# A change to a kernel

A Trainium2 kernel in Tile for eight cores. Each change is traced through the code before it is run; then its result is given, and at the end why.

## The inputs

From the reference program:

~~~python
D_MODEL = 1024
BATCH = 1
SEQ = 2048
DEPTH = 1
CTX_LEN = 256
GRID_W = 64
HG_HEADS = 8
HG_HEAD_DIM = 128
HG_WIDTH = HG_HEADS * HG_HEAD_DIM
CONV_GROUPS = 8
CONV_WIDTH = 1024
CONV_K = 3
MIX_WIDTH = HG_WIDTH + CONV_WIDTH
HG_COLS = 5 * HG_WIDTH
CONV_COLS = 4 * CONV_WIDTH
IN_COLS = HG_COLS + CONV_COLS
CHUNK = 64
EPS = 1e-6
kernel_name = 'hymba_hgrn2_shortconv_prefix_dit'
_drawn_inputs = setup_float32
def setup_float32(seed: int = 0) -> dict:
    key = jax.random.key(0)
    ks = jax.random.split(key, 13)
    f32 = jnp.float32
    x = jax.random.normal(ks[0], (BATCH, SEQ, D_MODEL), f32)
    c = jax.random.normal(ks[1], (BATCH, D_MODEL), f32)
    ctx = jax.random.normal(ks[2], (BATCH, CTX_LEN, D_MODEL), f32)
    c_ctx = jax.random.normal(ks[3], (D_MODEL,), f32)
    norm_w = 1.0 + 0.02 * jax.random.normal(ks[4], (DEPTH, D_MODEL), f32)
    w_ada = 0.5 * D_MODEL ** -0.5 * jax.random.normal(ks[5], (DEPTH, D_MODEL, 3 * D_MODEL), f32)
    b_ada = 0.02 * jax.random.normal(ks[6], (DEPTH, 3 * D_MODEL), f32)
    w_in = D_MODEL ** -0.5 * jax.random.normal(ks[7], (DEPTH, D_MODEL, IN_COLS), f32)
    hg_lb_logits = 0.1 * jax.random.normal(ks[8], (2, DEPTH + 1, HG_WIDTH), f32)
    hg_onorm_w = 1.0 + 0.02 * jax.random.normal(ks[9], (DEPTH, HG_HEAD_DIM), f32)
    conv_w = CONV_K ** -0.5 * jax.random.normal(ks[10], (DEPTH, CONV_K, CONV_WIDTH), f32)
    w_out = MIX_WIDTH ** -0.5 * jax.random.normal(ks[11], (DEPTH, MIX_WIDTH, D_MODEL), f32)
    final_norm_w = 1.0 + 0.02 * jax.random.normal(ks[12], (D_MODEL,), f32)
    return {'x': x, 'c': c, 'ctx': ctx, 'c_ctx': c_ctx, 'norm_w': norm_w, 'w_ada': w_ada,
            'b_ada': b_ada, 'w_in': w_in, 'hg_lb_logits': hg_lb_logits, 'hg_onorm_w': hg_onorm_w,
            'conv_w': conv_w, 'w_out': w_out, 'final_norm_w': final_norm_w}
def setup_float32(seed=0):
    import zlib
    import numpy as np
    out = dict(_drawn_inputs(seed))
    spreads = {}
    factors = {'ctx': 64.0,
     'c_ctx': 64.0,
     'norm_w': 6.53,
     'b_ada': 2.905,
     'hg_lb_logits': 33.684,
     'hg_onorm_w': 64.0,
     'final_norm_w': 8.357}
    for name, (base, spread) in spreads.items():
        noise = np.random.default_rng([zlib.crc32(name.encode()), seed]).standard_normal(out[name].shape)
        drawn = base * np.exp(spread * noise) if base else spread * noise
        out[name] = __import__('jax').numpy.asarray(drawn.astype(out[name].dtype))
    for name, factor in factors.items():
        out[name] = (out[name] * factor).astype(out[name].dtype)
    return out
def setup_inputs():
    return {k: jnp.asarray(v).astype(jnp.bfloat16) for k, v in setup_float32(0).items()}
~~~

## The kernel

This version passes the check below. Parts that the changes do not touch are left out, as marked.

~~~python
from concourse import mybir
import concourse.bass as bass
from concourse.masks import make_identity
from concourse.libnrt import (
    PhysicalAddress,
    get_dma_mask_from_physical,
    logical_to_physical_core_id,
)
BF = mybir.dt.bfloat16
F32 = mybir.dt.float32
I32 = mybir.dt.int32
U16 = mybir.dt.uint16
A = mybir.AluOpType
AF = mybir.ActivationFunctionType
EPS = 1e-6
MESH = ("core_a", "core_b", "hbm")
GROUPS = [list(range(8))]
def input_shard_spec():
    return {
        "w_ada": (None, None, MESH),
        "b_ada": (None, MESH),
        "hg_lb_logits": (None, None, MESH),
        "conv_w": (None, None, MESH),
    }
def kernel(tc, ins, outs):
    nc = tc.nc
    out = outs[0]
    V, G, S, PE, SY = nc.vector, nc.gpsimd, nc.scalar, nc.tensor, nc.sync
    pid = SY.partition_id()
# ... lines 30 to 33 left out
    ):
        def bank(tag, name, dt=F32, n=512):
            return pp.tile([128, n], dt, name=name, tag=tag)
        S.preload_act_table_set("silu_and_others")
        crow = cst.tile([16, 128], BF, name="crow")
        brow = cst.tile([11, 128], BF, name="brow")
        rows = cst.tile([8, 128], BF, name="rows")
        xo = [cst.tile([128, 1024], BF, name=f"xo{h}", tag=f"xo{h}") for h in range(2)]
        xc = cst.tile([32, 1024], BF, name="xc", tag="xc")
        def load_x(h):
            for gg in range(2):
                SY.dma_start(out=xo[h][64 * gg:64 * gg + 64, :],
                             in_=ins["x"][0, bass.ds(pid * 64 + 512 * (2 * h + gg), 64), :])
        wada = cst.tile([128, 8, 384], BF, name="wada", tag="ycv0")
        wav = ins["w_ada"][0].rearrange("(k p) c -> p k c", p=128)
        S.dma_start(out=wada[:, 0:4], in_=wav[:, 0:4])
        load_x(0)
        SY.dma_start(out=wada[:, 4:8], in_=wav[:, 4:8])
        load_x(1)
        G.dma_start(out=crow[0:8, :], in_=ins["c"][0].rearrange("(k p) -> k p", p=128))
        G.dma_start(out=crow[8:16, :], in_=ins["c_ctx"][:].rearrange("(k p) -> k p", p=128))
        G.dma_start(out=brow[3:11, :], in_=ins["norm_w"][0].rearrange("(k p) -> k p", p=128))
        G.dma_start(out=brow[0:3, :], in_=ins["b_ada"][0].rearrange("(k p) -> k p", p=128))
        W = [cst.tile([128, 8, 128], BF, name=f"W{j}", tag=f"W{j}") for j in range(9)]
        wv = ins["w_in"][0].rearrange("(k p) (j c) -> p j k c", p=128, j=9)
        wo = [None] + [cst.tile([128, 4, 1024], BF, name=f"wo{q_}") for q_ in range(1, 4)]
        wos = cst.tile([128, 4, 4, 128], BF, name="wos", tag="ycv0")
        woc = ins["w_out"][0].rearrange("(q k p) c -> p q k c", p=128, k=4)
        def load_w(j, after=None, k0=0):
            if after is not None:
                V.tensor_copy(out=W[j][0:1, k0, 0:1], in_=after)
            return SY.dma_start(out=W[j][:, k0:], in_=wv[:, j, k0:, bass.ds(pid * 128, 128)])
        load_w(2)
        load_w(3)
        SY.dma_start(out=rows[0:4, :], in_=ins["hg_lb_logits"][:, :, :].rearrange("a b p -> (a b) p"))
        SY.dma_start(out=rows[4:7, :], in_=ins["conv_w"][0])
        SY.dma_start(out=rows[7:8, :], in_=ins["hg_onorm_w"][:, :])
        ident = cst.tile([128, 128], BF, name="ident")
        make_identity(nc, ident[:])
        ones = cst.tile([128, 128], BF, name="ones")
        V.memset(ones[:], 1.0)
        mhalf = cst.tile([128, 4], F32, name="mhalf")
        V.memset(mhalf[:], -0.5)
        eps1 = cst.tile([128, 1], F32, name="eps1")
        V.memset(eps1[:], EPS)
        ip = cst.tile([128, 32], I32, name="ip")
        it = cst.tile([128, 32], I32, name="it")
# ... lines 81 to 86 left out
        def keep_warm(n, rhs):
            for _ in range(n):
                PE.matmul(warm[:, 0:rhs.shape[-1]], lhsT=ones[:], rhs=rhs, start=True, stop=True)
        ssq = cst.tile([128, 3, 2], F32, name="ssq")
        rr = cst.tile([128, 3], F32, name="rr")
        junk = cst.tile([128, 1024], BF, name="junk", tag="X0")
        hs = [cst.tile([128, 8, 2, 64], BF, name=f"hs{h}", tag=f"hs{h}") for h in range(2)] + [cst.tile([128, 8, 32], BF, name="hs2")]
        hT = [cst.tile([128, 8, 512 if g < 4 else 256], BF, name=f"hT{g}", tag=f"hT{g}") for g in range(5)]
        ada = cst.tile([128, 8, 6], F32, name="ada")
        cols = cst.tile([128, 43], F32, name="cols")
        ada1 = cst.tile([128, 3, 2], F32, name="ada1")
        sc = cst.tile([128, 2, 8], BF, name="sc")
        xs = xo + [xc]
        def sumsq(h):
            n, x = (128, xo[h]) if h < 2 else (32, xc)
            w = 512 if h == 0 else 1024
            S.activation(out=junk[0:n, 0:w], in_=x[:, 0:w], func=AF.Square, scale=1.0 / 32, accum_out=ssq[0:n, h, 0:1])
            if h:
                return
            V.scalar_tensor_tensor(out=junk[0:n, 512:1024], in0=x[:, 512:1024], scalar=1.0 / 1024, in1=x[:, 512:1024],
                                   op0=A.mult, op1=A.mult, accum_out=ssq[0:n, h, 1:2])
        def rsq(h):
            n = 128 if h < 2 else 32
            sl = slice(h, h + 1)
            G.tensor_scalar(out=rr[0:n, sl], in0=ssq[0:n, h, 0:1], scalar1=ssq[0:n, h, 1:2] if h == 0 else 0.0,
                            scalar2=EPS, op0=A.add, op1=A.add)
            G.tensor_tensor(out=rr[0:n, sl], in0=rr[0:n, sl], in1=mhalf[0:n, 0:1], op=A.pow)
        def spread(h):
            n = 128 if h < 2 else 32
            dg = dgs[h] = wk.tile([128, 128], BF, name="dg", tag="dg", bufs=2)
            V.tensor_scalar(out=dg[0:n, 0:n], in0=ident[0:n, 0:n], scalar1=rr[0:n, h:h + 1], scalar2=None, op0=A.mult)
# ... lines 118 to 135 left out
        def share(g):
            src = hs[g // 2][:, :, g % 2, :] if g < 4 else hs[2][:]
            if g < 2:
                return [cc.remote_dma_broadcast_einops(hT[g][:, 4 * i:4 * i + 4], src[:, 4 * i:4 * i + 4],
                                                       remote_sem=cc.sems[(g, 9 + g)[i]], repeat="R p k t -> S p k (R t)")
                        for i in range(2)]
            return cc.remote_dma_broadcast_einops(hT[g][:], src, remote_sem=cc.sems[g], repeat="R p k t -> S p k (R t)")
        def arrive(g, inc):
            if g < 2:
                for i in range(2):
                    cc.wait_inc(cc.sems[(g, 9 + g)[i]], inc[i], acquire=[hT[g][:, 4 * i:4 * i + 4]])
            else:
                cc.wait_inc(cc.sems[g], inc, acquire=[hT[g][:]])
        def modulate(g):
            v = 0 if g < 4 else 1
            for k in range(8):
                x = hT[g][:, k]
                if g == 0 and k > 6:
                    S.activation(out=x, in_=x, func=AF.Identity, scale=gs[:, v, k:k + 1], bias=sh[:, v, k:k + 1])
                else:
                    (G if g == 4 else V).tensor_scalar(out=x, in0=x, scalar1=gs[:, v, k:k + 1], scalar2=sh[:, v, k:k + 1],
                                    op0=A.mult, op1=A.add)
        acc = tc.collective(replica_groups=GROUPS, shared_outs=[ada[:]] + [t[:] for t in hT + wo[1:]], sems=11)
        cc = acc.__enter__()
        pc0 = bank("tp", "pc0", BF, 1024)
        PE.transpose(pc0[:, 0:16], crow[:, :], ident[0:16, 0:16])
        sumsq(0)
        S.activation(out=sc[:].rearrange("p a k -> p (a k)"), in_=pc0[:, 0:16], func=AF.Silu)
# ... lines 164 to 169 left out
        pcb = bank("lv", "pcb", BF, 1024)
        PE.transpose(pcb[:, 0:11], brow[:, :], ident[0:11, 0:11])
        spread(0)
        V.tensor_copy(out=cols[:, 32:43], in_=pcb[:, 0:11])
        V.tensor_tensor(out=ada1[:], in0=pada[:, 0:6].rearrange("p (b v) -> p b v", b=3),
                        in1=cols[:, 32:35].unsqueeze(2).broadcast_to([128, 3, 2]), op=A.add)
        inc = cc.remote_dma_broadcast_einops(
            ada[:], ada1[:].rearrange("p b v -> p (b v)"), remote_sem=cc.sems[5], repeat="R p f -> S p R f")
        sumsq(1)
        rsq(1)
        normalise(0)
        i0 = share(0)
        V.tensor_copy(out=xc[0:1, 0:1], in_=hs[0][0:1, 7, 0, 0:1])
        SY.dma_start(out=xc[:], in_=ins["ctx"][0, bass.ds(pid * 32, 32), :])
        spread(1)
        normalise(1)
        cc.wait_inc(cc.sems[5], inc, acquire=[ada[:]])
        adav = ada[:].rearrange("p r (b v) -> p v (r b)", v=2)
        gs = cst.tile([128, 2, 8], F32, name="gs")
        sh = cst.tile([128, 2, 8], F32, name="sh")
        for v in range(2):
            V.scalar_tensor_tensor(out=gs[:, v, :], in0=adav[:, v, 8:16], scalar=1.0,
                                   in1=cols[:, 35:43], op0=A.add, op1=A.mult)
            V.tensor_copy(out=sh[:, v, :], in_=adav[:, v, 0:8])
        keep_warm(2, xo[0][:, 0:512])
        i1, i2 = share(1), share(2)
        arrive(0, i0)
        modulate(0)
        load_w(0, hs[1][0:1, 7, 0, 0:1])
        pcol = bank("lv", "pcol", BF, 1024)
        PE.transpose(pcol[:, 0:8], rows[:, :], ident[0:8, 0:8])
        V.tensor_copy(out=cols[:, 24:32], in_=pcol[:, 0:8])
        fa = cst.tile([128, 2], F32, name="fa")
        fb = cst.tile([128, 2], F32, name="fb")
        dl = cst.tile([128, 2], F32, name="dl")
        lg = cols[:, 24:28].rearrange("p (a b) -> p a b", b=2)
        V.tensor_tensor(out=dl[:], in0=lg[:, :, 0], in1=lg[:, :, 1], op=A.subtract)
        S.activation(out=dl[:], in_=dl[:], func=AF.Tanh, scale=0.5)
        V.tensor_scalar(out=fb[:], in0=dl[:], scalar1=-0.25, scalar2=0.25, op0=A.mult, op1=A.add)
        V.tensor_scalar(out=fa[:], in0=dl[:], scalar1=0.25, scalar2=0.75, op0=A.mult, op1=A.add)
        i3 = share(3)
        load_w(1, hT[0][0:1, 0, 0:1])
        arrive(1, i1)
        modulate(1)
        V.tensor_scalar(out=ip[:], in0=ip[:], scalar1=31, scalar2=None, op0=A.bitwise_and)
        V.tensor_tensor(out=ip[:], in0=ip[:], in1=it[:], op=A.bitwise_xor)
        masks = cst.tile([128, 5, 32], U16, name="masks")
# ... lines 217 to 219 left out
        for j in (4, 7, 5, 8, 6):
            wl = load_w(j, hT[1][0:1, 0, 0:1])
        V.tensor_copy(out=wos[0:1, 0, 0, 0:1], in_=hT[1][0:1, 0, 0:1])
        for q_ in range(4):
            SY.dma_start(out=wos[:, q_], in_=woc[:, q_, :, bass.ds(pid * 128, 128)])
        fnw = {n: cst.tile([128, 1024 // n], BF, name=f"fnw{n}") for n in (2, 4)}
        with tc.issue_after(wl.ins):
            for n in (2, 4):
                for c in range(n):
                    SY.dma_start(out=fnw[n][128 // n * c:128 // n * (c + 1), :],
                                 in_=ins["final_norm_w"][1024 // n * c:1024 // n * (c + 1)].unsqueeze(0).broadcast_to([128 // n, 1024 // n]))
        gcol = cst.tile([128, 1], F32, name="gcol")
        res = {}
        xr1 = cst.tile([128, 1024], BF, name="xr1", tag="xo1")
        xr = [xr1[:, 0:512], xr1[:, 512:1024], cst.tile([128, 512], BF, name="xr2", tag="hs0")]
        with tc.issue_after(wl.ins):
            for i, p in enumerate(((2, None), (3, None), (0, 0), (0, 1))):
                nt = 2 if p[1] is None else 4
                m, w = 128 // nt, 1024 // nt
                res[p] = xr[i][:, 0:w] if i < 2 else xr[2][:, 256 * (i - 2):256 * (i - 1)]
                for c in range(nt):
                    SY.dma_start(out=res[p][m * c:m * c + m, :],
                                 in_=ins["x"][0, bass.ds(pid * 64 + 512 * p[0] + m * (p[1] or 0), m), w * c:w * c + w])
        SY.dma_start(out=gcol[:], in_=ada[:].rearrange("p r f -> p (r f)")[:, bass.ds(pid * 2 + 32, 1)])
        NCH = (8, 8, 2)
        th, T, T16, K, Q, q, VT = [], [], [], [], [], [], []
        KA = cst.tile([128, 2, 2, 128, 8], BF, name="KA", tag="KA")
        QA = cst.tile([128, 2, 2, 128, 8], BF, name="QA", tag="QA")
        for h in range(3):
            n = NCH[h]
            T.append([cst.tile([128, 2, 128 >> l, n], F32, name=f"T{h}{l}", tag=f"T{n}_{l}", bufs=2 if l == 7 else 1) for l in range(8)])
            th.append([T[h][0][:, d] for d in range(2)])
            T16.append([cst.tile([128, 2, 128 >> l, n], BF, name=f"Tb{h}{l}", tag=f"Tb{n}_{l}") for l in range(7)])
            K.append(KA[:, h] if h < 2 else cst.tile([128, 2, 128, n], BF, name="K2"))
            VT.append(cst.tile([128, n, 128], BF, name=f"VT{h}"))
            if h < 2:
                Q.append(QA[:, h])
                q.append(cst.tile([128, 128, n], BF, name=f"q{h}", tag="q", bufs=2))
        def place(g):
            return (g // 2, 4 * (g % 2), 4) if g < 4 else (2, 0, 2)
        pend, ready, turn = [], [], [0]
        def block(name, steps, evac):
            turn[0] ^= 1
            tag = ("pj", "cj")[turn[0]]
            while sum(t == tag for t, _, _ in pend) > 1:
                flush(1)
            ps = bank(tag, name)
            for u in steps(ps):
                u()
                yield
            pend.append((tag, name, lambda: evac(ps)))
        def flush(n=None):
            for _ in range(len(pend) if n is None else n):
                _, name, ev = pend.pop(0)
                ev()
                ready.append(name)
        def cols_of(j, g):
            n = 512 if g < 4 else 256
            def steps(ps):
                return [lambda k=k: PE.matmul(ps[:, 0:n], lhsT=W[j][:, k, :], rhs=hT[g][:, k, :],
                                              start=(k == 0), stop=(k == 7)) for k in range(8)]
            return steps
        def zblock(g, d):
            h, c0, n = place(g)
            def evac(ps):
                f = th[h][d][:, :, c0:c0 + n]
                S.activation(out=f.rearrange("p t c -> p c t"),
                             in_=ps[:, 0:128 * n].rearrange("p (c t) -> p c t", t=128), func=AF.Tanh, scale=0.5)
                S.activation(out=f, in_=f, func=AF.Identity, scale=fb[:, d:d + 1], bias=fa[:, d:d + 1])
            return block(f"z{g}{d}", cols_of(2 + d, g), evac)
        def qblock(g):
            h, c0, n = place(g)
            def evac(ps):
                S.activation(out=q[h][:, :, c0:c0 + n].rearrange("p t c -> p c t"),
                             in_=ps[:].rearrange("p (c t) -> p c t", t=128), func=AF.Copy)
            return block(f"q{g}", cols_of(0, g), evac)
        def vblock(g):
            h, c0, n = place(g)
            def steps(ps):
                def unit(i, k0):
                    for k in range(k0, k0 + 4):
                        PE.matmul(ps[:, i * 128:(i + 1) * 128], lhsT=hT[g][:, k, 128 * i:128 * i + 128],
                                  rhs=W[1][:, k, :], start=(k == 0), stop=(k == 7))
                return [lambda i=i, k0=k0: unit(i, k0) for i in range(n) for k0 in (0, 4)]
            def evac(ps):
                S.activation(out=VT[h][:, c0:c0 + n, :].rearrange("p c v -> p (c v)"), in_=ps[:, 0:128 * n], func=AF.Copy)
            return block(f"v{g}", steps, evac)
        def kprep(h):
            for d in range(2):
                V.tensor_scalar(out=K[h][:, d], in0=th[h][d], scalar1=-1.0, scalar2=1.0, op0=A.mult, op1=A.add)
        def tree(h, eng=None):
            for l in range(7):
                src = T[h][l][:].rearrange("p d (b e) c -> p (d b) e c", e=2)
                G.tensor_tensor(out=T[h][l + 1][:].rearrange("p d b c -> p (d b) c"),
                                in0=src[:, :, 0, :], in1=src[:, :, 1, :], op=A.mult)
                if eng is not None and l < 6:
                    eng.tensor_copy(out=T16[h][l + 1][:], in_=T[h][l + 1][:])
        def cast(h, l):
            if l > 6:
                return
            S.activation(out=T16[h][l][:], in_=T[h][l][:], func=AF.Copy)
        def scale_blocks(h, l, arr, d, e):
            n, c = NCH[h], 1 << l
            x = arr[:, :, :, :].rearrange("p m (b e i) c -> p m b e i c", e=2, i=c)
            t = T16[h][l][:].rearrange("p d (b e) c -> p d b e c", e=2)
            dT, dA = d
            nb = 64 >> l
            a = x[:, dA, :, e]
            return V.tensor_tensor(out=a, in0=a,
                            in1=t[:, dT, :, 1 - e, :].unsqueeze(2).broadcast_to([128, nb, c, n]), op=A.mult)
        def update_k(h, l):
            scale_blocks(h, l, K[h], (0, 0), 0)
            scale_blocks(h, l, K[h], (1, 1), 1)
        def update_q(h, l):
            scale_blocks(h, l, Q[h], (0, 1), 1)
            scale_blocks(h, l, Q[h], (1, 0), 0)
        def interleaved(arr, l, j, ch):
            c = 1 << l
            full = arr[:]
            pstride = full.ap[0][0]
            off = full.offset + (32 * j) * 8 + ch
            return bass.AP(full.tensor, off, [[pstride, 128], [2 * c * 8, 16 // c], [128 * 8 + c * 8, 2], [8, c]])
        def merged(arr, l):
            c = 1 << l
            full = arr[:]
            x = cst.tile([128, 8, 128], BF, name="X", tag=f"X{l % 2}")
            S.activation(
                out=x[:].rearrange("p c (b e i) -> p c b e i", e=2, i=c), func=AF.Copy,
                in_=bass.AP(full.tensor, full.offset,
                            [[full.ap[0][0], 128], [1, 8], [2 * c * 8, 64 // c], [128 * 8 + c * 8, 2], [8, c]]))
            return x
        At = []
        def intra(h, nfs):
            At.append(cst.tile([128, 8, 128], BF, name=f"At{h}"))
            at = At[h]
            D = wk.tile([128, 8, 32], BF, name="D", tag="D", bufs=2)
            kd = cst.tile([128, 8, 128], BF, name="kd", tag="xc")
# ... lines 357 to 372 left out
            for l in range(5):
# ... lines 374 to 381 left out
                for ch in range(8):
                    for j in range(4):
                        PE.matmul(ps[32 * j:32 * j + 32, 32 * ch:32 * ch + 32], lhsT=x[:, ch, 32 * j:32 * j + 32],
                                  rhs=interleaved(Q[h], l, j, ch), start=True, stop=True, tile_position=(0, 32 * j))
                V.copy_predicated(out=D[:], mask=masks[:, l, :].unsqueeze(1).broadcast_to([128, 8, 32]),
                                  data=ps[:, 0:256].rearrange("p (c t) -> p c t", t=32))
                update_q(h, l)
# ... lines 389 to 396 left out
            for ch in range(8):
                for j in range(4):
                    b = slice(32 * j, 32 * j + 32)
                    o = slice(32 * (j ^ 1), 32 * (j ^ 1) + 32)
                    PE.matmul(ps[b, 32 * ch:32 * ch + 32], lhsT=x[:, ch, b], rhs=Q[h][:, (j & 1) ^ 1, o, ch],
                              start=True, stop=True, tile_position=(0, 32 * j))
            for j in range(4):
                b = slice(32 * j, 32 * j + 32)
# ... lines 405 to 413 left out
            for ch in range(8):
                for j in range(4):
# ... lines 416 to 418 left out
                    PE.matmul(ps[b, 64 * ch:64 * ch + 64], lhsT=x[:, ch, b], rhs=Q[h][:, 1 - e, o, ch],
                              start=True, stop=True, tile_position=(0, 32 * j))
            for e in range(2):
                b = slice(64 * e, 64 * e + 64)
# ... lines 423 to 427 left out
        KT = [cst.tile([128, 2, n, 128], BF, name=f"KT{h}", tag=f"KT{n}", bufs=1 if n == 2 else 2) for h, n in enumerate(NCH)]
        def ktrans(h):
            n = NCH[h]
            for d in range(2):
                ps = bank("tp", f"kt{h}{d}", BF, 1024)
                for ch in range(n):
                    PE.transpose(ps[:, ch * 128:(ch + 1) * 128], K[h][:, d, :, ch], ident[:])
                o = KT[h][:, d].rearrange("p c k -> p (c k)")
                if d == 0:
                    S.activation(out=o, in_=ps[:, 0:128 * n], func=AF.Copy)
                else:
                    V.tensor_copy(out=o, in_=ps[:, 0:128 * n])
        St = [[cst.tile([128, 8, 128], BF, name=f"St{d}{h}") for h in range(2)] for d in range(2)]
        sctx = cst.tile([128, 2, 128], BF, name="sctx")
        def state(d, c):
            return St[d][c // 8][:, c % 8, :]
        h_done = [False]
        def ubank(d, chunks):
            ps = bank(("tp", "lv" if h_done[0] else "tp")[d], f"u{d}c{chunks[0]}")
            for i, c in enumerate(chunks):
                if c == (15, 0)[d]:
                    continue
                h, ch = (2, c - 16) if c >= 16 else (c // 8, c % 8)
                PE.matmul(ps[:, 128 * i:128 * i + 128], lhsT=KT[h][:, d, ch, :], rhs=VT[h][:, ch, :], start=True, stop=True)
            return ps
        def decay(d, c):
            h, ch = (2, c - 16) if c >= 16 else (c // 8, c % 8)
            return T[h][7][:, d, 0, ch:ch + 1]
        def ctx_states():
            for d in range(2):
                order = ((16, 17), (17, 16))[d]
                ps = ubank(d, order)
                V.tensor_copy(out=sctx[:, d, :], in_=ps[:, 0:128])
                V.scalar_tensor_tensor(out=state(d, 0 if d == 0 else 15), in0=sctx[:, d, :], scalar=decay(d, order[1]),
                                       in1=ps[:, 128:256], op0=A.mult, op1=A.add)
        def chain(plan):
            banks = [ubank(d, ch) for d, ch in plan]
            for i in range(4):
                for (d, ch), ps in zip(plan, banks):
                    c = ch[i]
                    nx = c + 1 if d == 0 else c - 1
                    if 0 <= nx <= 15:
                        V.scalar_tensor_tensor(out=state(d, nx), in0=state(d, c), scalar=decay(d, c),
                                               in1=ps[:, 128 * i:128 * i + 128], op0=A.mult, op1=A.add)
        yhg = [cst.tile([128, 8, 64], BF, name=f"yhg{g}") for g in range(4)]
        ycv = [cst.tile([128, 8, 64], BF, name=f"ycv{g}", tag="ycv0" if g == 2 else f"ycv{g}") for g in range(4)]
        sg = [cst.tile([128, 512], BF, name=f"sg{g}", tag=f"sg{g}") for g in range(4)]
        def slot(y, g):
            return y[g][:]
        def byrank(a):
            return a.rearrange("p (r i) -> p r i", i=64)
        pos, rs = {}, {}
        rb = [wk.tile([128, 2, 4], BF, name=f"rb{h}") for h in range(2)]
        def outputs(g):
            h, c0 = g // 2, 4 * (g % 2)
            po = pos[g] = bank("lv", f"po{g}")
            for i in range(4):
                ch, c = c0 + i, 4 * g + i
                o = po[:, i * 128:(i + 1) * 128]
                PE.matmul(o, lhsT=VT[h][:, ch, :], rhs=At[h][:, ch, :], start=True, stop=False)
                PE.matmul(o, lhsT=state(0, c), rhs=Q[h][:, 1, :, ch], start=False, stop=False)
                PE.matmul(o, lhsT=state(1, c), rhs=Q[h][:, 0, :, ch], start=False, stop=True)
            sq = wk.tile([128, 512], BF, name="sq", tag="sq", bufs=2)
            S.activation(out=sq[:], in_=po[:], func=AF.Square)
            yield
            p2 = bank("tp", f"pss{g}")
            for i in range(4):
                PE.matmul(p2[:, i:i + 1], lhsT=sq[:, 128 * i:128 * i + 128], rhs=ones[:, 0:1], start=True, stop=True)
            r4 = wk.tile([128, 4], F32, name="r4", tag="r4", bufs=2)
            V.tensor_scalar(out=r4[:], in0=p2[:, 0:4], scalar1=1.0 / 128, scalar2=EPS, op0=A.mult, op1=A.add)
            G.tensor_tensor(out=rb[h][:, g % 2], in0=r4[:], in1=mhalf[:], op=A.pow)
            yield
        def spread_norms(h):
            dr = tc.dram_tile([128, 8], BF, name=f"dr{h}")
            rs[h] = wk.tile([128, 128, 2, 4], BF, name="rs", tag="rs", bufs=1)
            SY.dma_start(out=dr[:, :], in_=rb[h][:].rearrange("p g i -> p (g i)"))
            SY.dma_start(out=rs[h][:].rearrange("p t g i -> p (t g i)"),
                         in_=dr[:, :].flatten().unsqueeze(0).broadcast_to([128, 1024]))
        def normed(g):
            y1 = wk.tile([128, 512], BF, name="y1", tag="y1", bufs=1)
            V.scalar_tensor_tensor(out=y1[:].rearrange("p (i t) -> p i t", i=4), in0=pos[g][:].rearrange("p (i t) -> p i t", i=4),
                                   scalar=cols[:, 31:32], in1=rs[g // 2][:, :, g % 2, :].rearrange("p t i -> p i t"),
                                   op0=A.mult, op1=A.mult)
            V.tensor_tensor(out=slot(yhg, g), in0=byrank(y1[:]), in1=byrank(sg[g][:]), op=A.mult)
            send(0, g)
        up = [cst.tile([128, 8, 66], BF, name=f"up{i}") for i in range(2)]
        for u in up:
            V.memset(u[:, :, 0:1], 0.0)
            V.memset(u[:, :, 65:66], 0.0)
        def conv(g):
            cg = wk.tile([128, 512], BF, name="cg", tag="cg", bufs=2)
            sl = wk.tile([128, 512], BF, name="sl", tag="sl", bufs=2)
            u = up[g % 2]
            a = [wk.tile([128, 8, 64], BF, name=f"cva{t}", tag=f"cva{t}", bufs=1) for t in range(3)]
            def e_cg(ps):
                S.activation(out=cg[:], in_=ps[:], func=AF.Copy)
            def e_h(ps):
                V.tensor_tensor(out=u[:, :, 1:65], in0=ps[:].rearrange("p (r w) -> p r w", w=64),
                                in1=cg[:].rearrange("p (r w) -> p r w", w=64), op=A.mult)
                for t in range(2):
                    S.activation(out=a[t][:], in_=u[:, :, t:t + 64], func=AF.Copy, scale=cols[:, 28 + t:29 + t])
                V.tensor_scalar(out=a[2][:], in0=u[:, :, 2:66], scalar1=cols[:, 30:31], scalar2=None, op0=A.mult)
            def e_gate(ps):
                S.activation(out=sl[:], in_=ps[:], func=AF.Silu)
                V.tensor_tensor(out=a[0][:], in0=a[0][:], in1=a[1][:], op=A.add)
                V.tensor_tensor(out=a[0][:], in0=a[0][:], in1=a[2][:], op=A.add)
            def e_bg(ps):
                bv = wk.tile([128, 512], BF, name="bv", tag="bv", bufs=2)
                V.tensor_tensor(out=bv[:], in0=ps[:], in1=a[0][:].rearrange("p r w -> p (r w)"), op=A.mult)
                V.tensor_tensor(out=slot(ycv, g), in0=byrank(bv[:]), in1=byrank(sl[:]), op=A.mult)
                if g < 2 and not opened:
                    held.append(g)
                else:
                    send(1, g)
            for j, ev in ((7, e_cg), (5, e_h), (8, e_gate), (6, e_bg)):
                yield from block(f"c{j}g{g}", cols_of(j, g), ev)
        def gate(g):
            def evac(ps):
                S.activation(out=sg[g][:], in_=ps[:], func=AF.Silu)
            return block(f"g{g}", cols_of(4, g), evac)
        yart = [[cst.tile([128, 2, 8, 64], BF, name=f"yar{b}{h}", tag=f"W{2 * b + h}") for h in range(2)] for b in range(2)]
        yar = [[yart[b][g // 2][:, g % 2] for g in range(4)] for b in range(2)]
        incs = {}
        opened, held = [], []
        def link(b, g):
            if b == 1 and g < 2:
                return fcc, fcc.sems[4 + g]
            return ycc, ycc.sems[4 * b + g]
        def send(b, g):
            c, sem = link(b, g)
            incs[b, g] = c.remote_dma_broadcast_einops(yar[b][g][:], (yhg, ycv)[b][g][:], remote_sem=sem,
                                                       rearrange="R p S f -> S p R f")
        def recv(b, g):
            c, sem = link(b, g)
            c.wait_inc(sem, incs[b, g], acquire=[yar[b][g][:]])
        order = tc.manual_schedule(engines={mybir.EngineType.PE, mybir.EngineType.Activation,
                                            mybir.EngineType.Pool, mybir.EngineType.DVE})
# ... lines 565 to 592 left out
        def fill(n):
            return [next(stream, "end") for _ in range(n)][-1] != "end"
        def until(name):
            while name not in ready:
                if not any(nm == name for _, nm, _ in pend):
                    next(stream, None)
                else:
                    flush()
        pcs, s2s, sent, rooted = {}, {}, [], []
        def tiles(p):
            return 2 if p[1] is None else 4
        def opart(p, b):
            g, sub = p
            nt = tiles(p)
            m, w = 128 // nt, 1024 // nt
            lo = 0 if sub is None else 32 * sub
            h, gg = g // 2, g % 2
            first = p not in pcs
            if first:
                pcs[p] = bank(("cj", "pj")[gg] if h else "lv", f"pc{g}{sub}")
            def mm(lhsT, rhs, start, stop):
                for c in range(nt):
                    PE.matmul(pcs[p][m * c:m * c + m, 0:w], lhsT=lhsT, rhs=rhs(slice(w * c, w * c + w)),
                              start=start, stop=stop, tile_position=(0, m * c))
            direct = p in res
            if first and not direct:
                mm(ident[:, 64 * gg + lo:64 * gg + lo + m], lambda cs: xo[h][:, cs], True, False)
                yield
            for r in range(8):
                mm(yar[b][g][:, r, lo:lo + m], lambda cs: wo[2 * b + r // 4][:, r % 4, cs], first and direct and r == 0, r == 7 and not first)
                yield
        def square(p):
            w = 1024 // tiles(p)
            s2 = s2s[p] = wk.tile([128, 2], F32, name="s2", tag="s2", bufs=2)
            if p in res:
                y = cst.tile([128, 512], F32, name="y", tag=("hs1", "W4")[len(sent) % 2])
                V.tensor_tensor(out=y[:, 0:w], in0=pcs[p][:, 0:w], in1=res[p], op=A.add)
                pcs[p] = y
            S.activation(out=junk2[:, 0:w], in_=pcs[p][:, 0:w], func=AF.Square, accum_out=s2[:, 0:1])
            if p == (1, 1):
                yw = s2s[p, "w"] = cst.tile([128, 256], BF, name="yw", tag="hs1")
                V.tensor_tensor(out=yw[:, 0:w], in0=pcs[p][:, 0:w], in1=fnw[tiles(p)][:], op=A.mult)
        def final(p):
            return fin[p[0]][:] if p[1] is None else fin[p[0]][:, p[1]]
        def stats(p):
            w, s2 = 1024 // tiles(p), s2s[p]
            pq = bank("tp", f"pq{p[0]}{p[1]}")
            PE.matmul(pq[:, 0:1], lhsT=fold[tiles(p)], rhs=s2[:, 0:1], start=True, stop=True)
            if rooted:
                S.activation(out=s2[:, 1:2], in_=pq[:, 0:1], func=AF.Sqrt, scale=1.0 / 1024, bias=eps1[:])
                V.reciprocal(out=s2[:, 1:2], in_=s2[:, 1:2])
            else:
                V.tensor_scalar(out=s2[:, 1:2], in0=pq[:, 0:1], scalar1=1.0 / 1024, scalar2=EPS, op0=A.mult, op1=A.add)
                G.tensor_tensor(out=s2[:, 1:2], in0=s2[:, 1:2], in1=mhalf[:, 0:1], op=A.pow)
        def scale(p):
            w, s2 = 1024 // tiles(p), s2s[p]
            if (p, "w") in s2s:
                V.tensor_scalar(out=final(p)[:, 0, :], in0=s2s[p, "w"][:, 0:w], scalar1=s2[:, 1:2], scalar2=None, op0=A.mult)
                return
            V.scalar_tensor_tensor(out=final(p)[:, 0, :], in0=pcs[p][:, 0:w], scalar=s2[:, 1:2], in1=fnw[tiles(p)][:],
                                   op0=A.mult, op1=A.mult)
        def finish(p):
            stats(p)
            scale(p)
        def collect(p):
            g, sub = p
            nt = tiles(p)
            m = 128 // nt
            r_ = fcc.sems[(2, 3, 0, 1)[g] if not sub else 6 + g]
            for arm in tc.SwitchCoreId([mybir.EngineType.Pool], n=128):
                r = arm.logical % 8
                base = arm.logical - r
                t = logical_to_physical_core_id(base)
                pa = PhysicalAddress.from_phys(t)
                mask = get_dma_mask_from_physical(int(arm) % 128, t)
                if r:
                    fcc.remote_dma(final(p)[:, r, :], final(p)[:, 0, :], remote_sem=r_, pid=pa.pnc, routing_id=pa.rid,
                                   dma_engine_mask=mask)
                else:
                    tot = sum(bin(get_dma_mask_from_physical(logical_to_physical_core_id(base + s), t)).count("1")
                              for s in range(1, 8))
                    fcc.wait_inc(r_, tot, acquire=[final(p)])
                    if p == (1, 1):
                        for c in range(2, nt):
                            store(G, p, c)
            sent.append(p)
        def store(eng, p, c):
            nt, w = tiles(p), 1024 // tiles(p)
            o = out[0, 512 * p[0]:512 * p[0] + 512, w * c:w * c + w].rearrange("(r s i) j -> s i r j", s=nt // 2, r=8)[p[1] or 0]
            eng.dma_start(out=o, in_=final(p)[128 // nt * c:128 // nt * (c + 1), :, :])
        def drive(it, n=None):
            k = 0
            while (n is None or k < n) and next(it, "end") != "end":
                k += 1
        until("z10")
        sumsq(2)
        rsq(2)
        arrive(2, i2)
        modulate(2)
        until("z11")
        cast(0, 0)
        kprep(0)
# ... lines 695 to 703 left out
        until("q1")
        started = False
        for l in intra(0, (8, 8, 8, 8, 10, 10, 12)):
            if not started and l >= 4 and "z31" in ready:
                started = True
                kprep(1)
                G.tensor_copy(out=T16[1][0][:], in_=T[1][0][:])
# ... lines 711 to 713 left out
        wo[0] = cst.tile([128, 4, 1024], BF, name="wo0", tag="T8_0")
        dgf = wk.tile([128, 128], BF, name="dgf")
        gbc = cst.tile([128, 128], BF, name="gbc")
        for l in intra(1, (8,) * 7):
# ... lines 718 to 723 left out
            if l == 1:
                V.tensor_scalar(out=dgf[:], in0=ident[:], scalar1=gcol[:, 0:1], scalar2=None, op0=A.mult)
                for k in range(2):
                    update_k(2, k)
            if l == 2:
                pg = bank("tp", "pg")
                PE.matmul(pg[:, 0:128], lhsT=ones[:], rhs=dgf[:], start=True, stop=True)
                S.activation(out=gbc[:], in_=pg[:, 0:128], func=AF.Copy)
                for k in range(2, 5):
                    update_k(2, k)
            if l == 3:
                for k in range(5, 7):
                    update_k(2, k)
                V.tensor_tensor(out=wos[:].rearrange("p q k c -> p (q k) c"), in0=wos[:].rearrange("p q k c -> p (q k) c"),
                                in1=gbc[:].unsqueeze(1).broadcast_to([128, 16, 128]), op=A.mult)
                iw = [cc.remote_dma_broadcast_einops(wo[q_][:], wos[:, q_], remote_sem=cc.sems[5 + q_],
                                                     repeat="R p k c -> S p k (R c)") for q_ in (1, 2, 3)]
                for q_ in (1, 2, 3):
                    cc.wait_inc(cc.sems[5 + q_], iw[q_ - 1], acquire=[wo[q_][:]])
            if l == 4:
                ktrans(2)
# ... lines 745 to 752 left out
        acc.__exit__(None, None, None)
        ybl = tc.collective(replica_groups=GROUPS, shared_outs=[yart[0][0][:], yart[0][1][:], yart[1][1][:], wo[0][:]], sems=9)
        ycc = ybl.__enter__()
        iw0 = ycc.remote_dma_broadcast_einops(wo[0][:], wos[:, 0], remote_sem=ycc.sems[8], repeat="R p k c -> S p k (R c)")
        ktrans(1)
        fill(8)
        flush()
        chain([(0, (4, 5, 6, 7))])
        fill(4)
        h_done[0] = True
        chain([(1, (15, 14, 13, 12)), (0, (8, 9, 10, 11))])
        flush()
# ... lines 765 to 768 left out
        fill(4)
        h_done[0] = False
        def rest():
            for c in ((7, 6, 5, 4), (3, 2, 1, 0)):
                chain([(1, c)])
                yield
        def run(gens, nf):
            gens = list(gens)
            while gens:
                for it in list(gens):
                    if next(it, "end") == "end":
                        gens.remove(it)
                        continue
                    flush()
                    fill(nf)
# ... lines 784 to 793 left out
        spread_norms(0)
        ycc.wait_inc(ycc.sems[8], iw0, acquire=[wo[0][:]])
        foldt = cst.tile([128, 2, 128], F32, name="fold", tag="X0")
        fold = {2: foldt[:, 0], 4: foldt[:, 1]}
        junk2 = cst.tile([128, 512], BF, name="junk2", tag="X1")
        for c in range(2):
            V.tensor_copy(out=fold[2][:, 64 * c:64 * c + 64], in_=ident[:, 0:64])
            V.tensor_tensor(out=fold[2][:, 64 * c:64 * c + 64], in0=fold[2][:, 64 * c:64 * c + 64], in1=ident[:, 64:128], op=A.add)
        for c in range(4):
            V.tensor_tensor(out=fold[4][:, 32 * c:32 * c + 32], in0=fold[2][:, 0:32], in1=fold[2][:, 32:64], op=A.add)
# ... lines 804 to 810 left out
        normed(1)
        square((2, None))
        flush()
        recv(0, 3)
        recv(1, 3)
        drive(opart((3, None), 0))
        it = opart((3, None), 1)
        drive(it, 2)
        stats((2, None))
        for b, g in ((0, 0), (0, 1)):
            recv(b, g)
        ybl.__exit__(None, None, None)
        fin = [cst.tile([128, 2, 8, 256] if g < 2 else [128, 8, 512], BF, name=f"fin{g}", tag=("KA", "QA", "hT2", "hT3")[g])
               for g in range(4)]
        with tc.collective(replica_groups=GROUPS, shared_outs=[yart[1][0][:]] + [t[:] for t in fin], sems=8) as fcc:
            opened.append(1)
            for g in held:
                send(1, g)
            scale((2, None))
            collect((2, None))
            drive(it)
            square((3, None))
            until("c6g1")
            finish((3, None))
            collect((3, None))
            S.preload_act_table_set("sqrt_and_others")
            rooted.append(1)
            recv(1, 0)
            last = None
            for p in ((0, 0), (0, 1), (1, 0), (1, 1)):
                if p == (1, 0):
                    recv(1, 1)
                for b in (0, 1):
                    it = opart(p, b)
                    if b == (last in res) and last is not None:
                        drive(it, 5 if b else 8)
                        finish(last)
                        collect(last)
                        last = None
                    drive(it)
                square(p)
                last = p
            finish(last)
            collect(last)
            with tc.If(pid == 0):
                for p in sent:
                    for c in range(2 if p == (1, 1) else tiles(p)):
                        store(SY, p, c)
        order.__exit__(None, None, None)
~~~

## The check

Each version is built for the chip and then run in the instruction-level simulator with its race detector on. The run must end, and the outputs must be finite and agree with the reference within bounds. A version can fail by a data race, a semaphore race, a deadlock, NaN or inf, wrong values, a read of memory that it has not written, or a refusal by the build. The simulator fills memory that was never written with NaN and refuses most reads of bytes that still belong to an earlier tile. Tile gives a tile its slot at its first write; tiles of one tag take their slots in the order in which the code first writes them, while other ready work may be reordered; a deadlock over slots is found when the kernel is built. The race detector takes semaphore waits and drains, with what follows from them, as order. Queue order serves between TensorE's matmuls and transposes, except in the row-tile case below; on another engine it does not order a compute instruction's write after an earlier compute instruction's read, whatever the distance. It also counts as data races, when nothing orders them, two engines on one PSUM bank and 32-partition quadrant, reads included; two matmuls from different row tiles of one tiling mode into one bank and quadrant; and two Pool instructions in which different Q7 cores both read or both write the same 16 partitions, the cores being counted from each operand's start partition. A wait on an engine's compute instruction covers its earlier compute instructions. Most reads of SBUF or PSUM bytes last written under another tensor's name are refused, padding included.

## Change 1, to the kernel above

~~~diff
--- before.py
+++ after.py
@@ -240,6 +240,11 @@
                 for c in range(nt):
                     SY.dma_start(out=res[p][m * c:m * c + m, :],
                                  in_=ins["x"][0, bass.ds(pid * 64 + 512 * p[0] + m * (p[1] or 0), m), w * c:w * c + w])
+        xg = cst.tile([64, 1024], BF, name="xg", tag="xo0")
+        with tc.issue_after(wl.ins):
+            for s_ in range(2):
+                xq = ins["x"][0, 512 + 256 * s_:768 + 256 * s_, :].rearrange("(a r) c -> r a c", r=4)
+                SY.dma_start(out=xg[32 * s_:32 * s_ + 32, :], in_=xq[bass.ds(pid % 4, 1), bass.ds(pid // 4 * 32, 32), :].squeeze(0))
         SY.dma_start(out=gcol[:], in_=ada[:].rearrange("p r f -> p (r f)")[:, bass.ds(pid * 2 + 32, 1)])
         NCH = (8, 8, 2)
         th, T, T16, K, Q, q, VT = [], [], [], [], [], [], []
@@ -473,8 +478,10 @@
         ycv = [cst.tile([128, 8, 64], BF, name=f"ycv{g}", tag="ycv0" if g == 2 else f"ycv{g}") for g in range(4)]
         sg = [cst.tile([128, 512], BF, name=f"sg{g}", tag=f"sg{g}") for g in range(4)]
         def slot(y, g):
-            return y[g][:]
-        def byrank(a):
+            return y[g][:] if g != 1 else y[g][:].rearrange("p (q r) (s i) -> p s q i r", q=2, s=2)
+        def byrank(a, g):
+            if g == 1:
+                return a.rearrange("p (s q i r) -> p s q i r", s=2, q=2, r=4)
             return a.rearrange("p (r i) -> p r i", i=64)
         pos, rs = {}, {}
         rb = [wk.tile([128, 2, 4], BF, name=f"rb{h}") for h in range(2)]
@@ -508,7 +515,7 @@
             V.scalar_tensor_tensor(out=y1[:].rearrange("p (i t) -> p i t", i=4), in0=pos[g][:].rearrange("p (i t) -> p i t", i=4),
                                    scalar=cols[:, 31:32], in1=rs[g // 2][:, :, g % 2, :].rearrange("p t i -> p i t"),
                                    op0=A.mult, op1=A.mult)
-            V.tensor_tensor(out=slot(yhg, g), in0=byrank(y1[:]), in1=byrank(sg[g][:]), op=A.mult)
+            V.tensor_tensor(out=slot(yhg, g), in0=byrank(y1[:], g), in1=byrank(sg[g][:], g), op=A.mult)
             send(0, g)
         up = [cst.tile([128, 8, 66], BF, name=f"up{i}") for i in range(2)]
         for u in up:
@@ -534,7 +541,7 @@
             def e_bg(ps):
                 bv = wk.tile([128, 512], BF, name="bv", tag="bv", bufs=2)
                 V.tensor_tensor(out=bv[:], in0=ps[:], in1=a[0][:].rearrange("p r w -> p (r w)"), op=A.mult)
-                V.tensor_tensor(out=slot(ycv, g), in0=byrank(bv[:]), in1=byrank(sl[:]), op=A.mult)
+                V.tensor_tensor(out=slot(ycv, g), in0=byrank(bv[:], g), in1=byrank(sl[:], g), op=A.mult)
                 if g < 2 and not opened:
                     held.append(g)
                 else:
@@ -616,7 +623,7 @@
                               start=start, stop=stop, tile_position=(0, m * c))
             direct = p in res
             if first and not direct:
-                mm(ident[:, 64 * gg + lo:64 * gg + lo + m], lambda cs: xo[h][:, cs], True, False)
+                mm(ident[0:64, lo:lo + m], lambda cs: xg[:, cs], True, False)
                 yield
             for r in range(8):
                 mm(yar[b][g][:, r, lo:lo + m], lambda cs: wo[2 * b + r // 4][:, r % 4, cs], first and direct and r == 0, r == 7 and not first)
@@ -632,8 +639,11 @@
             if p == (1, 1):
                 yw = s2s[p, "w"] = cst.tile([128, 256], BF, name="yw", tag="hs1")
                 V.tensor_tensor(out=yw[:, 0:w], in0=pcs[p][:, 0:w], in1=fnw[tiles(p)][:], op=A.mult)
-        def final(p):
-            return fin[p[0]][:] if p[1] is None else fin[p[0]][:, p[1]]
+        def land(p, r):
+            g, sub = p
+            if g == 1:
+                return fq[sub, r // 4][:, r % 4, :]
+            return fin[g][:, r, :] if sub is None else fin[g][:, sub, r, :]
         def stats(p):
             w, s2 = 1024 // tiles(p), s2s[p]
             pq = bank("tp", f"pq{p[0]}{p[1]}")
@@ -647,9 +657,9 @@
         def scale(p):
             w, s2 = 1024 // tiles(p), s2s[p]
             if (p, "w") in s2s:
-                V.tensor_scalar(out=final(p)[:, 0, :], in0=s2s[p, "w"][:, 0:w], scalar1=s2[:, 1:2], scalar2=None, op0=A.mult)
+                V.tensor_scalar(out=land(p, 0), in0=s2s[p, "w"][:, 0:w], scalar1=s2[:, 1:2], scalar2=None, op0=A.mult)
                 return
-            V.scalar_tensor_tensor(out=final(p)[:, 0, :], in0=pcs[p][:, 0:w], scalar=s2[:, 1:2], in1=fnw[tiles(p)][:],
+            V.scalar_tensor_tensor(out=land(p, 0), in0=pcs[p][:, 0:w], scalar=s2[:, 1:2], in1=fnw[tiles(p)][:],
                                    op0=A.mult, op1=A.mult)
         def finish(p):
             stats(p)
@@ -666,20 +676,29 @@
                 pa = PhysicalAddress.from_phys(t)
                 mask = get_dma_mask_from_physical(int(arm) % 128, t)
                 if r:
-                    fcc.remote_dma(final(p)[:, r, :], final(p)[:, 0, :], remote_sem=r_, pid=pa.pnc, routing_id=pa.rid,
-                                   dma_engine_mask=mask)
+                    fcc.remote_dma(land(p, r), land(p, 0), remote_sem=fcc.sems[8 + sub] if g == 1 and r > 3 else r_,
+                                   pid=pa.pnc, routing_id=pa.rid, dma_engine_mask=mask)
                 else:
-                    tot = sum(bin(get_dma_mask_from_physical(logical_to_physical_core_id(base + s), t)).count("1")
-                              for s in range(1, 8))
-                    fcc.wait_inc(r_, tot, acquire=[final(p)])
-                    if p == (1, 1):
-                        for c in range(2, nt):
-                            store(G, p, c)
+                    adds = [bin(get_dma_mask_from_physical(logical_to_physical_core_id(base + s), t)).count("1")
+                            for s in range(1, 8)]
+                    if g == 1:
+                        fcc.wait_inc(r_, sum(adds[:3]), acquire=[fq[sub, 0][:]])
+                        fcc.wait_inc(fcc.sems[8 + sub], sum(adds[3:]), acquire=[fq[sub, 1][:]])
+                    else:
+                        fcc.wait_inc(r_, sum(adds), acquire=[fin[g][:] if sub is None else fin[g][:, sub]])
             sent.append(p)
-        def store(eng, p, c):
+        def store(p):
+            g, sub = p
             nt, w = tiles(p), 1024 // tiles(p)
-            o = out[0, 512 * p[0]:512 * p[0] + 512, w * c:w * c + w].rearrange("(r s i) j -> s i r j", s=nt // 2, r=8)[p[1] or 0]
-            eng.dma_start(out=o, in_=final(p)[128 // nt * c:128 // nt * (c + 1), :, :])
+            if g == 1:
+                for q_ in range(2):
+                    t0 = 512 + 256 * sub + 128 * q_
+                    SY.dma_start(out=out[0, t0:t0 + 128, :].rearrange("(i r) (c j) -> c i r j", r=4, c=4),
+                                 in_=fq[sub, q_][:].rearrange("(c i) r j -> c i r j", c=4))
+                return
+            for c in range(nt):
+                o = out[0, 512 * g:512 * g + 512, w * c:w * c + w].rearrange("(r s i) j -> s i r j", s=nt // 2, r=8)[sub or 0]
+                SY.dma_start(out=o, in_=(fin[g][:] if sub is None else fin[g][:, sub])[128 // nt * c:128 // nt * (c + 1), :, :])
         def drive(it, n=None):
             k = 0
             while (n is None or k < n) and next(it, "end") != "end":
@@ -820,9 +839,10 @@
         for b, g in ((0, 0), (0, 1)):
             recv(b, g)
         ybl.__exit__(None, None, None)
-        fin = [cst.tile([128, 2, 8, 256] if g < 2 else [128, 8, 512], BF, name=f"fin{g}", tag=("KA", "QA", "hT2", "hT3")[g])
-               for g in range(4)]
-        with tc.collective(replica_groups=GROUPS, shared_outs=[yart[1][0][:]] + [t[:] for t in fin], sems=8) as fcc:
+        fin = {g: cst.tile([128, 2, 8, 256] if g == 0 else [128, 8, 512], BF, name=f"fin{g}", tag=t)
+               for g, t in ((0, "KA"), (2, "hT2"), (3, "hT3"))}
+        fq = {(i // 2, i % 2): cst.tile([128, 4, 256], BF, name=f"fq{i}", tag=("T8_1", "Tb8_0", "Tb8_1", "T8_2")[i]) for i in range(4)}
+        with tc.collective(replica_groups=GROUPS, shared_outs=[yart[1][0][:]] + [t[:] for t in [*fin.values(), *fq.values()]], sems=10) as fcc:
             opened.append(1)
             for g in held:
                 send(1, g)
@@ -831,10 +851,10 @@
             drive(it)
             square((3, None))
             until("c6g1")
+            S.preload_act_table_set("sqrt_and_others")
+            rooted.append(1)
             finish((3, None))
             collect((3, None))
-            S.preload_act_table_set("sqrt_and_others")
-            rooted.append(1)
             recv(1, 0)
             last = None
             for p in ((0, 0), (0, 1), (1, 0), (1, 1)):
@@ -854,6 +874,5 @@
             collect(last)
             with tc.If(pid == 0):
                 for p in sent:
-                    for c in range(2 if p == (1, 1) else tiles(p)):
-                        store(SY, p, c)
+                    store(p)
         order.__exit__(None, None, None)
~~~

### Trace

1. The hunks in order.
 - `xg` [64,1024] BF on tag `xo0`, with two SY loads from `x`.
 - `slot`/`byrank` get a split view for g=1, and both Vector writes into `yhg[g]`/`ycv[g]` use it.
 - The residual matmul in `opart` becomes `ident[0:64, lo:lo+m]` by `xg`.
 - `final` becomes `land`; g=1 lands in `fq[sub, r//4]`.
 - `collect` splits its wait for g=1 over `r_` and `fcc.sems[8 + sub]`; the Pool stores go.
 - `store(p)` is all on SY, with a four-column-block view for g=1.
 - `fin` becomes a dict without g=1; four `fq` tiles sit on `T8_1`, `Tb8_0`, `Tb8_1`, `T8_2`; sems 8 to 10.
 - The sqrt preload and `rooted` move before `finish((3, None))`.

2. Does `xg` hold the right tokens? Partition 32s+i receives 512+256s+4a+r with a = 32(pid//4)+i and r = pid%4. That is 512+256s+128(pid//4)+4i+pid%4. For pid 0, s=0, i=0 it is 512; for pid 5, s=1, i=2 it is 905; for pid 7, s=1, i=31 it is 1023. The two loads cover partitions 0-31 and 32-63, so all 64 are written before the matmul.

3. Is the old `xo0` tile still needed? `opart` takes the indirect branch only for (1,0) and (1,1), since `res` holds the other four, and that branch now reads `xg`. The last printed reader of `xo[0]` is `keep_warm(2, xo[0][:, 0:512])`, issued before `xg` is written. Tile makes the new write wait for it. Readers in the left-out lines cannot be judged.

4. Does the residual matmul match? K is 64 on both operands, both starting at partition 0. The output is 32 partitions at 32c with `tile_position=(0, 32c)`. Columns lo..lo+31 of `ident` pick rows 32·sub+i. The following `yar` matmuls use the same row origin, so no second row tile of one mode enters the bank.

5. Does the g=1 view send matching tokens? Input position 256s+128q+4i+r goes to rank 4q+r, position 32s+i. Rank 5, s=1, i=2 takes position 256+128+8+1=393, which is token 905, as in step 2. The values agree.

6. Are those operands legal for `V.tensor_tensor`? The changed line is `out=slot(yhg, g), in0=byrank(y1[:], g), in1=byrank(sg[g][:], g)`.
 - Inputs walk s,q,i,r with steps 256,128,4,1, which is one contiguous run of 512.
 - The output tile is [128,8,64], so its steps are s 32 (count 2), q 256 (2), i 1 (32), r 64 (4).
 - Adjacent merging needs outer step = inner step × inner count. s over q: 32 against 512. q over i: 256 against 32. i over r: 1 against 256. None merges, so four free dims remain.
 - The Trainium skill's page on DVE scalar operands names this instruction's layout `s3s3d3_tt`, three 3-D patterns. Dim 0, the partition, is carried apart as start address and channel count, per the SBUF page. Three element steps is therefore the room.

7. Does passing code test this limit? `scale_blocks` gives `in1` [nb, c, n] with a zero step in the middle: three free dims, at the limit. `merged` uses four, but through `S.activation`, a different instruction. `tree` folds `(d b)` by hand before its `tensor_tensor`. No printed `tensor_tensor` has four. The same order in `e_bg` with `ycv[1]` repeats the fault. A reordering q,s,i,r would fit three, but the code writes s,q,i,r; whether the builder permutes dims is not shown.

8. Do the `fq` slots fit? Each tile is 4·256·2 = 2048 B. `T8_1` is 2·64·8·4 = 4096, `Tb8_0` is 4096, `Tb8_1` is 2048, `T8_2` is 2048. All fit, with no growth. Their printed readers (`tree`, `cast`, `scale_blocks`) belong to the work before the outputs, and the tiles are announced in `shared_outs`. `KA`, `hT2`, `hT3` are as before.

9. Do the semaphores balance? `r_` is 0,1 for g=2,3; 2,3 for sub 0; 6,7 for sub 1; the conv sends use 4,5; new are 8,9. Ten in all. Senders r=1..3 raise `r_`, waited with `sum(adds[:3])`. Senders r=4..7 raise 8+sub, waited with `sum(adds[3:])`. First sender 1, middle 4, last 7 each fall in one sum.

10. Are the stores right? `fq[sub,q]` at partition 32c+i, slot r holds token 512+256sub+128q+4i+r, columns 256c.. The DRAM view `(i r) (c j) -> c i r j` agrees. The source view `(c i) r j -> c i r j` has dim 1 stepping one partition; the DMA page warns that such a non-leading partition step mis-addresses. On that side c and i do merge to 128 rows, and r and j to 1024 elements, so the outcome depends on whether the builder merges them. This stays a second risk. The removed Pool stores for (1,1) are replaced, since both q blocks are now stored.

11. Does moving `rooted` break anything? After `until("c6g1")` the conv's Silu evacuations for g=1 are done. `finish((3, None))` then takes the Sqrt branch with `eps1`, written at the start, and a Vector reciprocal. This closes.

12. Data placement, slots and counts agree. The fault met first is at build: the `tensor_tensor` output of g=1 needs four free dims where the layout has three. It is certain on every schedule unless the builder reorders dims. The store's split partition view ranks second. The forecast is a refusal by the build.

Verdict before the run: the build refuses it (chance of passing: 36 in 100).

### Result

The version read memory that it had not written, or went out of bounds.

~~~text
concourse.bass_interp.WorkerFailure: Worker process crashed during simulation: 1 (exit code 1)
Worker 1 raised ValueError: fq0_2084: access pattern [[32768, 4], [256, 128], [1, 256]] at element offset 0, with 2-byte elements, spans bytes [0, 65536) of each partition, counted from the tensor's first byte there, but the tensor's bytes there are [0, 2048). On trn2 a run past the end does not wrap into the next partition: it lands on whatever is allocated after the tensor in the same one. Keep the access inside the tensor, or allocate one tensor that covers the whole range
~~~

## Why change 1 failed

Another version passed the same check. Against the failing version (the hunks that bear on the fault; 5 others are left out):

~~~diff
--- before.py
+++ after.py
@@ -642,7 +635,7 @@
         def land(p, r):
             g, sub = p
             if g == 1:
-                return fq[sub, r // 4][:, r % 4, :]
+                return fq[sub][:] if r == 0 else fd[sub][r, :, :].rearrange("i (c j) -> c i j", c=4)
             return fin[g][:, r, :] if sub is None else fin[g][:, sub, r, :]
         def stats(p):
             w, s2 = 1024 // tiles(p), s2s[p]
@@ -676,14 +669,17 @@
                 pa = PhysicalAddress.from_phys(t)
                 mask = get_dma_mask_from_physical(int(arm) % 128, t)
                 if r:
-                    fcc.remote_dma(land(p, r), land(p, 0), remote_sem=fcc.sems[8 + sub] if g == 1 and r > 3 else r_,
+                    src = land(p, 0)
+                    if g == 1:
+                        pass
+                    fcc.remote_dma(land(p, r), src, remote_sem=fcc.sems[8 + sub] if g == 1 and r > 3 else r_,
                                    pid=pa.pnc, routing_id=pa.rid, dma_engine_mask=mask)
                 else:
                     adds = [bin(get_dma_mask_from_physical(logical_to_physical_core_id(base + s), t)).count("1")
                             for s in range(1, 8)]
                     if g == 1:
-                        fcc.wait_inc(r_, sum(adds[:3]), acquire=[fq[sub, 0][:]])
-                        fcc.wait_inc(fcc.sems[8 + sub], sum(adds[3:]), acquire=[fq[sub, 1][:]])
+                        fcc.wait_inc(r_, sum(adds[:3]), acquire=[fd[sub][0:4]])
+                        fcc.wait_inc(fcc.sems[8 + sub], sum(adds[3:]), acquire=[fd[sub][4:8]])
                     else:
                         fcc.wait_inc(r_, sum(adds), acquire=[fin[g][:] if sub is None else fin[g][:, sub]])
             sent.append(p)
@@ -691,10 +687,10 @@
             g, sub = p
             nt, w = tiles(p), 1024 // tiles(p)
             if g == 1:
-                for q_ in range(2):
-                    t0 = 512 + 256 * sub + 128 * q_
-                    SY.dma_start(out=out[0, t0:t0 + 128, :].rearrange("(i r) (c j) -> c i r j", r=4, c=4),
-                                 in_=fq[sub, q_][:].rearrange("(c i) r j -> c i r j", c=4))
+                o = out[0, 512:1024, :].rearrange("(r s i) j -> s r i j", s=2, r=8)[sub]
+                SY.dma_start(out=o[0].rearrange("i (c j) -> c i j", c=4), in_=fq[sub][:])
+                SY.dma_start(out=o[1:4], in_=fd[sub][1:4])
+                SY.dma_start(out=o[4:8], in_=fd[sub][4:8])
                 return
             for c in range(nt):
                 o = out[0, 512 * g:512 * g + 512, w * c:w * c + w].rearrange("(r s i) j -> s i r j", s=nt // 2, r=8)[sub or 0]
@@ -841,8 +837,9 @@
         ybl.__exit__(None, None, None)
         fin = {g: cst.tile([128, 2, 8, 256] if g == 0 else [128, 8, 512], BF, name=f"fin{g}", tag=t)
                for g, t in ((0, "KA"), (2, "hT2"), (3, "hT3"))}
-        fq = {(i // 2, i % 2): cst.tile([128, 4, 256], BF, name=f"fq{i}", tag=("T8_1", "Tb8_0", "Tb8_1", "T8_2")[i]) for i in range(4)}
-        with tc.collective(replica_groups=GROUPS, shared_outs=[yart[1][0][:]] + [t[:] for t in [*fin.values(), *fq.values()]], sems=10) as fcc:
+        fq = [cst.tile([128, 256], BF, name=f"fq{i}", tag=("Tb8_1", "T8_2")[i]) for i in range(2)]
+        fd = [tc.dram_tile([8, 32, 1024], BF, name=f"fd{i}") for i in range(2)]
+        with tc.collective(replica_groups=GROUPS, shared_outs=[yart[1][0][:]] + [t[:] for t in fin.values()] + [t[1:8] for t in fd], sems=10) as fcc:
             opened.append(1)
             for g in held:
                 send(1, g)
~~~

The failing line is the g=1 branch of `store`: `in_=fq[sub, q_][:].rearrange("(c i) r j -> c i r j", c=4)`.

`fq[sub, q_]` is [128, 4, 256], so one partition row holds 1024 elements, or 2048 bytes. The view puts c first, stepping 32 rows (32·1024 = 32768 elements, count 4). The next dim, i, steps one whole row: 1024 elements, count 32. Since r steps 256, count 4, i and r combine into [256, 128]. That gives the printed [[32768, 4], [256, 128], [1, 256]].

The Trainium skill's DMA and SBUF pages state the deciding rule: partitions come from dim 0 alone, and later dims run on inside the partition. The message states its consequence, that a run past the end does not wrap into the next partition. The span is therefore (127·256 + 255 + 1)·2 = 65536 bytes against 2048.

The earlier store slices partitions in dim 0 (`final(p)[128 // nt * c:...]`), which kept it legal.

The repair makes `fq[sub]` [128, 256] and stores `fq[sub][:]` whole, with the c split on the DRAM side. Peers now land in the DRAM tiles `fd`, so no SBUF block split remains. This cures the fault.

The result on a chip would be wrong as well: the DMA page reports, measured on trn2, that such a pattern builds, runs and mis-addresses. This kernel was not run on a chip.

The trace in hindsight. Step 10 met the right line and cited the right warning, then left it open: "c and i do merge to 128 rows, and r and j to 1024 elements, so the outcome depends on whether the builder merges them." It looked at the source on its own. The DRAM side of the same DMA, `"(i r) (c j) -> c i r j"`, has c stepping 256 and i stepping 4096, so c and i cannot merge there. There i and r merge (4096 = 4·1024), as they do on the source, and this matches the printed [256, 128]. Unmerged, i would still step a whole row outside dim 0. Comparing both sides would have made this the main finding.

Step 12, resting on steps 6 and 7, ranked a build refusal over four free dims first and called it certain unless dims are reordered. The version built and reached simulation, so that forecast was wrong; whether the builder reordered the dims is not shown. The layout name alone did not establish a refusal. The printed store of the passing version takes 64 consecutive tokens per rank again, which needs no such operand; its `slot` and `byrank` lines are not printed. Nothing shown settles how a chip treats it.

To carry over. When a DMA view of an SBUF tile splits the partition dim into "(c i)", check that no dim after the first steps whole partition rows, and compare how the dims merge on both sides of the transfer. Put the blocking on the DRAM side or in separate DMAs, as the Trainium skill's DMA page advises.
